# A change to a kernel

A Trainium2 kernel in raw Bass. Each change is traced through the code before it is run; then its result is given, and at the end why.

## The inputs

From the reference program:

~~~python
D_MODEL = 1024
BATCH = 1
SEQ = 256
DEPTH = 1
N_MIXERS = 4
EPS = 1e-6
CONV_WIDTH = 31
HGRN_EXPAND = 128
HGRN_HEADS = D_MODEL // HGRN_EXPAND
HGRN_CHUNK = 64
POOL_WINDOWS = (2, 4, 8, 16)
POOL_GROUPS = len(POOL_WINDOWS)
POOL_DIM = D_MODEL // POOL_GROUPS
SB_HEADS = 16
SB_HEAD_DIM = D_MODEL // SB_HEADS
SB_BLOCK = 128
MOE_GROUPS = 4
MOE_EXPERTS_PER_GROUP = 8
MOE_EXPERTS = MOE_GROUPS * MOE_EXPERTS_PER_GROUP
MOE_TOP_K = 2
MOE_HIDDEN = D_MODEL // 2
MOE_BLOCK = 128
DEPTH_2 = 2
N_A = DEPTH_2 // 2
N_B = DEPTH_2 - N_A
H_A = 16
NOPE_A = 64
ROPE_A = 32
V_A = 64
Q_LORA = 768
KV_LORA = 256
WIDTH_A = H_A * V_A
QBLOCK = 128
H_B = 16
HD_B = 64
WIDTH_B = H_B * HD_B
MOBA_BLOCK = 256
MOBA_TOPK = 3
QCHUNK = 8
THETA = 10000.0
LN_EPS = 1e-5
RMS_EPS = 1e-6
ALPHA = (2 * DEPTH_2) ** 0.25
BETA = (8 * DEPTH_2) ** (-0.25)
_drawn_inputs = setup_inputs
def setup_inputs(seed=0):
    out = dict(first_inputs(seed))
    for name, value in second_inputs(seed + 1).items():
        if name != "x":
            out[name + "_2"] = value
    return out
def setup_inputs(seed=0):
    import zlib
    import numpy as np
    out = dict(_drawn_inputs(seed))
    spreads = {}
    factors = {'ada_b': 3.007,
     'norm_mix_g': 5.403,
     'conv_b_in': 8.0,
     'conv_b_dw': 7.356,
     'conv_ln_g': 4.909,
     'conv_ln_b': 6.692,
     'moe_b_rg': 8.0,
     'moe_b_re': 8.0,
     'mla_q_norm_2': 8.0,
     'mla_kv_norm_2': 8.0}
    for name, (base, spread) in spreads.items():
        noise = np.random.default_rng([zlib.crc32(name.encode()), seed]).standard_normal(out[name].shape)
        drawn = base * np.exp(spread * noise) if base else spread * noise
        out[name] = __import__('jax').numpy.asarray(drawn.astype(out[name].dtype))
    for name, factor in factors.items():
        out[name] = (out[name] * factor).astype(out[name].dtype)
    return out
~~~

## The kernel

This version passes the check below. Parts that the changes do not touch are left out, as marked.

~~~python
from contextlib import ExitStack
import numpy as np
import concourse.bass as bass
from concourse import mybir
ALU = mybir.AluOpType
ACT = mybir.ActivationFunctionType
F32 = mybir.dt.float32
I32 = mybir.dt.int32
AX = mybir.AxisListType
P = 128
T = 256
NT = T // P
D = 1024
KD = D // P
TAPS = 31
EXPERTS = 32
GROUPS = 4
PER_GROUP = EXPERTS // GROUPS
CHOICES = GROUPS + EXPERTS
HIDDEN = 512
KF = HIDDEN // P
SLOTS_A = 2 * T
WIN = 64
PADDED = SLOTS_A + WIN
NOWHERE = SLOTS_A
BIG = 1e30
EPS = 1e-6
LN_EPS = 1e-5
ALPHA = 4 ** 0.25
HEADS = 16
NOPE, ROPE = 64, 32
QK = NOPE + ROPE
HD = 64
KQ = 768 // P
KKV = 256 // P
SCALE_A = QK ** -0.5
SCALE_B = HD ** -0.5
SLOT = 4096
RING = 9
RING_C = 7
BODY = 3
LOOPS = EXPERTS // BODY
PEELED = EXPERTS - LOOPS * BODY
PE_TAPS = (3, 3, 3, 3, 3, 3, 3, 5)
POOL_TAPS = (8, 8, 8, 8, 8, 8, 8, 6)
PRODUCTS = 3
LAST = KD - 1
PE_ORDER = (0, 1, 2, 3, 4, 5, LAST, 6)
DIAGS = 8
SPLIT = 640
ROWS_AT = 13
GATES_AT = 13
C_IDENT, C_ONES = 0, P
R_STRICT, R_IOTA = 0, P
R_IOTA32 = R_IOTA
R_IOTA2 = P + SLOTS_A
R_COLS = 2 * P + SLOTS_A
A_MASK, A_COS, A_SIN = 0, T, 2 * T
A_COLS = 3 * T
B_COLS = 2 * T
VECTORS = [("ada_b", 48), ("conv_b_in", 16), ("norm_mix_g", 8), ("norm_ffn_g", 8), ("final_g", 8),
           ("conv_b_dw", 8), ("conv_ln_g", 8), ("conv_ln_b", 8), ("c", 8), ("mla_q_norm_2", 6),
           ("mla_kv_norm_2", 2), ("ln_g_2", 16), ("ln_b_2", 16), ("conv_w_dw", TAPS * KD)]
COL = {}
_at = 0
for _name, _n in VECTORS:
    COL[_name] = _at
    _at += _n
PAR = _at
def two_blocks(nc, A, out):
    with ExitStack() as ctx:
        def sb(name, shape, dt=F32):
            return ctx.enter_context(nc.sbuf_tensor(name, shape, dt))
        sems = {}
        def sem(name):
            if name not in sems:
                sems[name] = ctx.enter_context(nc.semaphore(name))
            return sems[name]
        R0 = RING * SLOT
        R = R0 + KD * T
        arena = sb("arena", [P, R + 13312])
        consts = sb("consts", [P, 2 * P])
        par = sb("par", [P, PAR])
        mod = sb("mod", [P, 48])
        der = sb("der", [P, 40])
        brow = sb("brow", [1, GROUPS + EXPERTS])
        table = sb("table", [1, 4 * EXPERTS + 4], I32)
        ps = [ctx.enter_context(nc.psum_tensor(f"bank{i}", [P, 512], F32)) for i in range(8)]
        def area(off, k, n):
            return arena[:, off:off + k * n].rearrange("p (k n) -> p k n", k=k)
        ident = consts[:, C_IDENT:C_IDENT + P]
        ones = consts[:, C_ONES:C_ONES + P]
        def col(name, j=0):
            return par[:, COL[name] + j:COL[name] + j + 1]
        a1, a2 = der[:, 8:16], der[:, 16:24]
# ... lines 96 to 98 left out
        sq = area(R + 2048, KD, T)
# ... lines 100 to 145 left out
        turned = area((RING_C + 1) * SLOT + 2048, KD, T)
        x_rows = area(R, NT, D)
        affine = area((RING_C + 1) * SLOT, 4, D)
        stats = area(R + 12312, NT, 20)
        def slot(s, k=KD, n=512):
            return arena[:, s * SLOT:s * SLOT + k * n].rearrange("p (k n) -> p k n", k=k)
        use, fills, reads = {}, [0] * 8, [0] * 8
        def plan(name, b, readers=1, counted=1):
            use[name] = (b, fills[b], reads[b], reads[b] + readers)
            fills[b] += counted
            reads[b] += readers
        plan("ms1", 3)
        for i in range(4):
            plan(("ada", i), i % 2)
            plan(("mod", i), 2)
        for j in range(KD):
            plan(("glu_a", j), 2 * (j % 2))
            plan(("glu_g", j), 2 * (j % 2) + 1)
        for j in range(KD):
            plan(("conv", j), 4 + j % 4, counted=0)
        plan("late", 0, counted=0)
        for i, b in ((4, 1), (6, 2), (8, 3)):
            plan(("ada", i), b)
            plan(("mod", i), b)
        plan("mean1", 4, readers=0)
        plan("var1", 5)
        for j in range(KD):
            plan(("proj1", j), j % 4)
        plan("ms2", 7)
        plan(("ada", 10), 6)
        plan(("mod", 10), 6)
        plan("logit_rows", 4)
        plan("logit", 5)
        for t in range(NT):
            for half in range(2):
                plan(("h2tok", t, half), 2 * t + half)
        plan("rank", 4, 1)
        for j in range(KD):
            plan(("gather", j), j % 4)
        BEFORE_EXPERTS = list(reads)
        for n in range(4):
            plan(("acc", n), 4 + n, readers=2, counted=0)
        plan("ms3", 7)
# ... lines 189 to 203 left out
        for layer in (0, 1):
# ... lines 205 to 226 left out
            for t in range(NT):
                for half in range(2):
                    if layer == 0:
                        plan(("back", t, half), 4 + 2 * t + half, readers=4)
        def may_fill(pe, name):
            b, _, before, _ = use[name]
            if before:
                pe.wait_ge(sem(f"bank{b}_read"), before)
            return ps[b]
        def filled(eng, name):
            b, n, _, _ = use[name]
            eng.wait_ge(sem(f"bank{b}_full"), n + 1)
            return ps[b]
        def full(name):
            return sem(f"bank{use[name][0]}_full")
        def read(name):
            return sem(f"bank{use[name][0]}_read")
        def moved(eng, name):
            b, _, _, after = use[name]
            eng.wait_ge(sem(f"bank{b}_read"), after)
        def partly_moved(eng, name, n):
            b, _, before, _ = use[name]
            eng.wait_ge(sem(f"bank{b}_read"), before + n)
        def adds_before(m):
            j = next(c for c in range(KD) if m < sum(POOL_TAPS[:c + 1]))
            return m - j if m > sum(POOL_TAPS[:j]) else m - j + 1
        def adds_through(j):
            return sum(POOL_TAPS[:j + 1]) - (j + 1)
        def rows_of(i):
            return sq[:, 0:2, :].rearrange("p j n -> p (j n)") if i == 10 else ada_rows
        def whole(s, n=SLOT):
            return arena[:, s * SLOT:s * SLOT + n]
        chunks = []
        def chunk(name, s, parts, last):
            chunks.append((name, s, parts, last))
        order = [("ada", i) for i in range(4)] + [("glu", i) for i in range(4)] \
# ... lines 263 to 271 left out
        CHUNKS_A = len(chunks)
        assert CHUNKS_A % RING == 0
        def next_c():
            return (RING_C - 1 + len(chunks) - CHUNKS_A) % RING_C
# ... lines 276 to 301 left out
        for i, (name, s, parts, _) in enumerate(chunks):
            if i == CHUNKS_A:
                EXPERT_BASE = list(count)
# ... lines 305 to 309 left out
        def arrived(eng, name):
            eng.wait_ge(sem(f"slot{place[name]}"), landed[name])
            return place[name]
# ... lines 313 to 315 left out
        GU_BANK, Y_BANK, T_BANK = ps[0], ps[1], ps[2]
        ACC = ps[4:8]
        C_T = BODY
        expert_w = [A["w_expert_gate"], A["w_expert_up"], A["w_expert_down"]]
        def overflow(eng):
            eng.wait_ge(sem("table_ready"), 1)
            most = eng.value_load(table[0:1, EXPERTS:EXPERTS + 1], min_val=0, max_val=T)
            return most > WIN
        S_P1, S_P2, S_W1, S_W2 = 1000, 1002, 1004, 1006
        block = ctx.enter_context(nc.Block())
        @block.sync
        def _(sp):
            def load(i):
                _, s, parts, _ = chunks[i]
                for dst, src in parts:
                    sp.dma_start(dst, src).then_inc(sem(f"slot{s}"), 16)
            for i in range(CHUNKS_A):
                if i >= RING:
                    filled(sp, chunks[i - RING][3])
                if chunks[i][0] == ("ada", 3):
                    half = SLOT // 2
                    s = chunks[i][1]
                    sp.dma_start(whole(s, half), A["w_ada"][3][:, 0:half]).then_inc(sem("ada_half"), 16)
                    sp.dma_start(arena[:, s * SLOT + half:(s + 1) * SLOT], A["w_ada"][3][:, half:SLOT]) \
                        .then_inc(sem(f"slot{s}"), 16)
                else:
                    load(i)
                if chunks[i][0] == ("ada", 1):
                    sp.dma_start(arena[:, R0:R], A["x_columns"]).then_inc(sem("x_in"), 16)
            def load_matrix(e, b, m):
                s = 3 * b + m
                src = expert_w[m][bass.ds(e, 1)].rearrange("e p n -> p (e n)")
                sp.dma_start(whole(s), src).then_inc(sem(f"slot{s}"), 16)
            for e in range(BODY):
                for m in range(3):
                    filled(sp, chunks[CHUNKS_A - RING + 3 * e + m][3])
                    load_matrix(e, e, m)
            def refill(e, b, freed_gate_up, freed_down):
                sp.wait_ge(gu_full, freed_gate_up)
                load_matrix(e + BODY, b, 0)
                load_matrix(e + BODY, b, 1)
                if freed_down is not None:
                    sp.wait_ge(y_full, freed_down)
                    load_matrix(e + (BODY - 1), (b - 1) % BODY, 2)
            for b in range(BODY):
                refill(b, b, b + 1, b or None)
            with sp.Fori(1, LOOPS - 1) as it:
                for b in range(BODY):
                    refill(it * BODY + b, b, it * BODY + (b + 1), it * BODY + b)
# ... lines 365 to 369 left out
            with sp.If(overflow(sp)):
# ... lines 371 to 376 left out
                sp.wait_ge(sem("over_done"), 3 * EXPERTS + 1)
            for i in range(CHUNKS_A, len(chunks)):
                n = i - CHUNKS_A
                s = chunks[i][1]
                if n >= RING_C:
                    filled(sp, chunks[i - RING_C][3])
                elif s == RING_C - 1:
                    sp.wait_ge(gu_full, LOOPS * BODY)
# ... lines 385 to 400 left out
        def _(pool):
# ... lines 402 to 425 left out
            pool.wait_ge(sem("diag_used"), made)
            pool.wait_ge(sem("pool_added"), adds_through(LAST))
            pool.wait_ge(sem("h2_ready"), KD)
            pool.memset(xg[:, :, SLOTS_A:PADDED], 0.0).then_inc(sem("pad_ready"), 1)
# ... lines 430 to 466 left out
            def scale_probs(n):
                pool.wait_ge(sem("sum_inverse"), n + 1)
                b = n % 4
                pool.tensor_scalar(prob[:, b, 0:P], prob[:, b, 0:P], srec[:, b, 0:1], 0.0, ALU.mult, ALU.add)
                pool.tensor_scalar(prob[:, b, P:3 * P], prob[:, b, P:3 * P], srec[:, b, 1:2], 0.0,
                                   ALU.mult, ALU.add).then_inc(sem("probs_ready"), 1)
# ... lines 473 to 503 left out
        def _(act):
            act.dma_start(par[:, :], A["vectors"]).then_inc(sem("par_in"), 16)
            act.dma_start(consts[:, :], A["k_base"]).then_inc(sem("consts_in"), 16)
            act.dma_start(brow[:, :], A["router_bias"]).then_inc(sem("router_in"), 16)
            def norm_std(name, n, eps):
                bank = filled(act, name)
                to = std if name in ("ms1", "var1", "ms2") else std2
                act.activation(to, bank[:, 0:T], ACT.Sqrt, bias=eps, scale=1.0 / n).then_inc(read(name), 1)
            act.wait_ge(sem("par_in"), 16)
            act.activation(cact[:, :, :], par[:, COL["c"]:COL["c"] + 8].unsqueeze(2).broadcast_to((P, KD, 32)),
                           ACT.Silu).then_inc(sem("c_ready"), 1)
            act.wait_ge(sem("x_in"), 16)
            for j in range(KD):
                act.activation(sq[:, j, :], xT[:, j, :], ACT.Square).then_inc(sem("squared0"), 1)
            def ada_row(i, at, n):
                bank = filled(act, ("ada", i))
                act.activation(rows_of(i)[:, at * P:(at + n) * P], bank[:, 0:n * P], ACT.Copy) \
                    .then_inc(read(("ada", i)), 1)
            ada_row(0, 0, 1)
            act.wait_ge(sem("eps_ready"), 2)
            norm_std("ms1", D, eps6)
            for i in (1, 2):
                ada_row(i, i, 1)
            for i in range(4):
                if i == 3:
                    ada_row(3, 3, 1)
                act.wait_ge(sem("a1_ready"), i + 1)
                act.activation(h[:, 2 * i, :], h[:, 2 * i, :], ACT.Identity, bias=mod[:, 2 * i:2 * i + 1],
                               scale=a1[:, 2 * i:2 * i + 1]).then_inc(sem("h_even"), 1)
            def sigmoid(j):
                bank = filled(act, ("glu_g", j))
                if j >= 4:
                    moved(act, ("glu_a", j - 4))
                act.activation(sg[:, j % 4, :], bank[:, 0:T], ACT.Sigmoid, bias=col("conv_b_in", KD + j)) \
                    .then_inc(read(("glu_g", j)), 1)
            def convolved(j):
                act.wait_ge(sem("sums_used"), j + 1)
                bank = ps[use[("conv", j)][0]]
                act.activation(y[:, j, :], bank[:, 0:T], ACT.Copy).then_inc(read(("conv", j)), 1)
            made = [0]
            def products(j, first, last):
                moved(act, ("glu_a", j))
                for i in range(first, min(last, POOL_TAPS[j])):
                    w, m = PE_TAPS[j] + i, made[0]
                    if m >= PRODUCTS:
                        act.wait_ge(sem("pool_added"), adds_before(m - PRODUCTS))
                    act.activation(product[:, m % PRODUCTS, :], u[:, j, w:w + T], ACT.Copy,
                                   scale=col("conv_w_dw", w * KD + j)).then_inc(sem("product_ready"), 1)
                    made[0] += 1
            sigmoid(0)
            for j in range(KD):
                products(j, 0, 4)
                if j < KD - 1:
                    sigmoid(j + 1)
                products(j, 4, 8)
                if j >= 2 and j < KD - 1:
                    convolved(j - 2)
            ada_row(4, 0, 2)
            convolved(5)
            ada_row(6, 2, 2)
            convolved(6)
            act.wait_ge(sem("sums_used"), KD)
            bank = ps[use["late"][0]]
            act.activation(y[:, LAST, :], bank[:, 0:T], ACT.Copy).then_inc(read("late"), 1)
            for j in range(KD):
                act.wait_ge(sem("centred1"), j + 1)
                act.activation(sq[:, j, :], y[:, j, :], ACT.Square).then_inc(sem("squared1"), 1)
            norm_std("var1", D, eps6)
            filled(act, ("mod", 4))
            ada_row(8, 0, 2)
            for j in range(KD):
                act.wait_ge(sem("normed1"), j + 1)
                act.activation(h[:, j, :], y[:, j, :], ACT.Silu, bias=col("conv_ln_b", j)) \
                    .then_inc(sem("act_ready"), 1)
            for j in range(KD):
                moved(act, ("proj1", j))
                act.activation(sq[:, j, :], xT[:, j, :], ACT.Square).then_inc(sem("squared2"), 1)
                if j == 0:
                    act.dma_start(rc, A["k_route"]).then_inc(sem("route_in"), 16)
                    act.dma_start(arena[:, R + 8704:R + 8704 + KD * CHOICES], A["w_router"][0]) \
                        .then_inc(sem("router_in"), 16)
            norm_std("ms2", D, eps6)
            for j in range(KD):
                act.wait_ge(sem("h2_scaled"), j + 1)
                act.activation(h2[:, j, :], scaled[:, j, :], ACT.Identity, bias=mod[:, 24 + j:25 + j]) \
                    .then_inc(sem("h2_ready"), 1)
            for t in range(NT):
                for half in range(2):
                    name = ("h2tok", t, half)
                    bank = filled(act, name)
                    act.activation(h2_tok[:, t, half * 512:(half + 1) * 512], bank[:, :], ACT.Copy) \
                        .then_inc(read(name), 1)
            filled(act, ("mod", 6))
            ada_row(10, 2, 2)
            act.wait_ge(sem("group_shifted"), 1)
            act.activation(small[:, 80:88], small[:, 80:88], ACT.Exp).then_inc(sem("group_exp"), 1)
# ... lines 600 to 604 left out
            def silu(full_sem, n, done):
                act.wait_ge(full_sem, n)
                act.activation(silu_g, GU_BANK[WIN:2 * WIN, :], ACT.Silu).then_inc(done, 1)
            def move_turned(full_sem, n, b, done):
                act.wait_ge(full_sem, n)
                act.activation(turned_e[b], T_BANK[:, :], ACT.Copy).then_inc(done, 1)
# ... lines 611 to 685 left out
            def out_norm(layer):
                for t in range(NT):
                    act.wait_ge(sem("moments_ready"), NT * layer + t + 1)
                    act.activation(stats[:, t, 14:15], stats[:, t, 13:14], ACT.Sqrt, bias=eps5) \
                        .then_inc(sem("row_deviation"), 1)
            def turned_back(t):
                name = ("back", t, 0)
                bank = filled(act, name)
                for j in range(KD // 2):
                    act.activation(xT[:, j, t * P:(t + 1) * P], bank[:, j * P:(j + 1) * P], ACT.Identity,
                                   bias=col("ln_b_2", j), scale=col("ln_g_2", j)).then_inc(read(name), 1)
# ... lines 697 to 719 left out
        def _(pe):
            pe.sem_inc(t_full, C_T)
            pe.wait_ge(sem("consts_in"), 16)
            def total(name, src, tiles, ready):
                bank = may_fill(pe, name)
                for k in range(tiles):
                    ready(k)
                    mm = pe.matmul(bank[:, 0:T], ones, src[:, k, :], start=(k == 0), stop=(k == tiles - 1))
                mm.then_inc(full(name), 1)
            def project(name, w, lo, m, rhs, k0=0, n=T, at=0, part=0, tiles=KD, done=True, ready=None):
                bank = ps[use[name][0]]
                for k in range(tiles):
                    if ready:
                        ready(k)
                    mm = pe.matmul(bank[part:part + m, at:at + n], w[:, k, lo:lo + m], rhs[:, k0 + k, :],
                                   start=(k == 0), stop=(k == tiles - 1))
                if done:
                    mm.then_inc(full(name), 1)
            def ada(first, n):
                pe.wait_ge(sem("c_ready"), 1)
                bank = may_fill(pe, ("ada", first))
                for i in range(n):
                    if first == 3:
                        pe.wait_ge(sem("ada_half"), 16)
                        w = slot(place["ada", 3])
                    else:
                        w = slot(arrived(pe, ("ada", first + i)))
                    for k in range(KD):
                        if first == 3 and k == KD // 2:
                            arrived(pe, ("ada", 3))
                        for c in range(4):
                            mm = pe.matmul(bank[32 * c:32 * c + 32, i * P:(i + 1) * P], cact[:, k, :],
                                           w[:, k, c * P:(c + 1) * P], start=(k == 0), stop=(k == KD - 1),
                                           skip_group_check=True)
                mm.then_inc(full(("ada", first)), 1)
            def ada_columns(first, at, n, to):
                bank = may_fill(pe, ("mod", first))
                moved(pe, ("ada", first))
                for i in range(n):
                    mm = pe.transpose(bank[:, to + i * P:to + (i + 1) * P],
                                      rows_of(first)[:, (at + i) * P:(at + i + 1) * P], ident)
                mm.then_inc(full(("mod", first)), 1)
            for b in range(4, 8):
                pe.matmul(ps[b][:, 0:T], ones, consts[:, 0:T], start=True, stop=True).then_inc(sem("primed"), 1)
            ada(0, 1)
            ada(1, 1)
            ada_columns(0, 0, 1, 0)
            total("ms1", sq, KD, lambda k: pe.wait_ge(sem("squared0"), k + 1))
            ada(2, 1)
            ada_columns(1, 1, 1, 0)
            ada_columns(2, 2, 1, 0)
            ada(3, 1)
            ada_columns(3, 3, 1, 0)
            def glu(j):
                w = slot(arrived(pe, ("glu", j // 2)))
                may_fill(pe, ("glu_a", j))
                project(("glu_a", j), w, (j % 2) * P, P, h,
                        ready=(lambda k: pe.wait_ge(sem("h_odd" if k % 2 else "h_even"), k // 2 + 1))
                        if j == 0 else None)
                may_fill(pe, ("glu_g", j))
                project(("glu_g", j), w, 256 + (j % 2) * P, P, h)
            made = [0]
            def convolve(j):
                n = PE_TAPS[j]
                if j == LAST:
                    to = may_fill(pe, "late")[:, 0:T]
                else:
                    to = ps[use[("conv", j)][0]][:, 0:T]
                    pe.wait_ge(sem("chain_odd" if j % 2 else "chain_even"), j // 2 + 1)
                pe.wait_ge(sem("u_edge"), 1)
                moved(pe, ("glu_a", j))
                for w in range(n):
                    pe.wait_ge(sem("diag_ready"), made[0] + 1)
                    mm = pe.matmul(to, diag[:, made[0] % DIAGS, :], u[:, j, w:w + T],
                                   start=(j == LAST and w == 0), stop=False, skip_group_check=True)
                    mm.then_inc(sem("diag_used"), 1)
                    made[0] += 1
                if j < LAST:
                    add_sum(j)
            def add_sum(j):
                to = ps[use["late" if j == LAST else ("conv", j)][0]][:, 0:T]
                pe.wait_ge(sem("pool_added"), adds_through(j))
                pe.matmul(to, ident, pool_sum[:, j % 2, :], start=False, stop=True, skip_group_check=True) \
                    .then_inc(sem("sums_used"), 1)
            for j in range(4):
                glu(j)
            for j in range(4):
                convolve(j)
                glu(4 + j)
            convolve(4)
            ada(4, 2)
            convolve(5)
            ada_columns(4, 0, 2, 2 * P)
            ada(6, 2)
            convolve(LAST)
            ada_columns(6, 2, 2, 2 * P)
            convolve(6)
            add_sum(LAST)
            total("mean1", y, KD, lambda k: moved(pe, ("conv", k)))
            total("var1", sq, KD, lambda k: pe.wait_ge(sem("squared1"), k + 1))
            ada(8, 2)
            ada_columns(8, 0, 2, 2 * P)
            for n in range(2):
                w = slot(arrived(pe, ("proj1", n)))
                for j in range(4 * n, 4 * n + 4):
                    may_fill(pe, ("proj1", j))
                    project(("proj1", j), w, (j % 4) * P, P, h,
                            ready=(lambda k: pe.wait_ge(sem("act_ready"), k + 1)) if j == 0 else None)
            total("ms2", sq, KD, lambda k: pe.wait_ge(sem("squared2"), k + 1))
            pe.wait_ge(sem("router_in"), 32)
            bank = may_fill(pe, "logit_rows")
            for k in range(KD):
                pe.wait_ge(sem("h2_ready"), k + 1)
                pe.matmul(bank[0:CHOICES, 0:T], wr[:, k, :], h2[:, k, :], start=(k == 0), stop=False)
            for t in range(NT):
                mm = pe.matmul(bank[0:CHOICES, t * P:(t + 1) * P], brow[0:1, :], ones[0:1, :],
                               start=False, stop=(t == NT - 1))
            mm.then_inc(full("logit_rows"), 1)
            def token_major(t, half):
                name = ("h2tok", t, half)
                bank = may_fill(pe, name)
                for j in range(4):
                    mm = pe.transpose(bank[:, j * P:(j + 1) * P], h2[:, 4 * half + j, t * P:(t + 1) * P], ident)
                mm.then_inc(full(name), 1)
            token_major(0, 0)
            bank = may_fill(pe, "logit")
            moved(pe, "logit_rows")
            for t in range(NT):
                mm = pe.transpose(bank[:, t * 64:t * 64 + CHOICES], logit_rows[:, t * P:(t + 1) * P],
                                  ident[0:CHOICES, 0:CHOICES])
            mm.then_inc(full("logit"), 1)
            token_major(0, 1)
            token_major(1, 0)
            token_major(1, 1)
            ada(10, 2)
            ada_columns(10, 2, 2, 2 * P)
            pe.wait_ge(sem("chosen"), 1)
            pe.wait_ge(sem("route_in"), 16)
            bank = may_fill(pe, "rank")
            strict = rc[:, R_STRICT:R_STRICT + P]
            picked = small[:, 384:448].rearrange("p (t e) -> p t e", t=NT)
            pe.matmul(bank[:, 0:32], strict, picked[:, 0, :], start=True, stop=True)
            pe.matmul(bank[:, 32:64], ones, picked[:, 0, :], start=True, stop=False)
            pe.matmul(bank[:, 32:64], strict, picked[:, 1, :], start=False, stop=True)
            pe.matmul(bank[:, 64:96], ones, picked[:, 0, :], start=True, stop=False)
            pe.matmul(bank[:, 64:96], ones, picked[:, 1, :], start=False, stop=True).then_inc(full("rank"), 1)
            for j in range(KD):
                name = ("gather", j)
                bank = may_fill(pe, name)
                for t in range(NT):
                    pe.wait_ge(sem("sel_ready"), t + 1)
                    moved(pe, ("h2tok", t, j // 4))
                    mm = pe.matmul(bank[:, :], h2_tok[:, t, j * P:(j + 1) * P], sel[:, t, :],
                                   start=(t == 0), stop=(t == NT - 1))
                mm.then_inc(full(name), 1)
            for b in range(8):
                if BEFORE_EXPERTS[b]:
                    pe.wait_ge(sem(f"bank{b}_read"), BEFORE_EXPERTS[b])
            def gate_up(b, wu, wg):
                for k in range(KD):
                    for half, w in ((0, wu), (1, wg)):
                        mm = pe.matmul(GU_BANK[half * WIN:(half + 1) * WIN, :], xw[b][:, k, :], w[:, k, :],
                                       start=(k == 0), stop=(k == KD - 1), skip_group_check=True)
                return mm
            def turn(b):
                for t in range(NT):
                    lo = KF * WIN + t * P
                    pe.transpose(T_BANK[:, lo:lo + P], weighted[b][:, t, :], ident)
                for f in range(KF):
                    mm = pe.transpose(T_BANK[:, f * WIN:(f + 1) * WIN], hid[:, f * P:(f + 1) * P],
                                      ident[0:WIN, 0:WIN])
                return mm
            def down(b, w):
                for f in range(KF):
                    for half in range(2):
                        mm = pe.matmul(Y_BANK[half * WIN:(half + 1) * WIN, :], hid_t[b][:, f, :],
                                       w[:, f, half * 512:(half + 1) * 512], start=(f == 0), stop=(f == KF - 1),
                                       skip_group_check=True)
                return mm
            def combine(b, first=False):
                for j in range(4):
                    for half in range(2):
                        rows_ = slice(half * WIN, (half + 1) * WIN)
                        mm = pe.matmul(ACC[2 * half + j // 2][:, (j % 2) * T:(j % 2 + 1) * T],
                                       y_e[rows_, j * P:(j + 1) * P], comb[b][rows_, :],
                                       start=(first and j % 2 == 0), stop=False, skip_group_check=True)
                return mm
            def begin(e, b, uses, first=False):
                pe.wait_ge(win_ready, e + 1)
                pe.wait_ge(sem(f"slot{3 * b}"), uses(3 * b, 0))
                pe.wait_ge(sem(f"slot{3 * b + 1}"), uses(3 * b + 1, 0))
                if not first:
                    pe.wait_ge(hid_ready, e)
                gate_up(b, slot(3 * b + 1), slot(3 * b)).then_inc(gu_full, 1)
            def finish(e, b, uses, second=False, third=False):
                b1, b2 = (b - 1) % BODY, (b - 2) % BODY
                pe.wait_ge(hid_ready, e)
                turn(b1).then_inc(t_full, 1)
                if not second:
                    pe.wait_ge(y_moved, e - 1)
                    combine(b2, first=third)
                pe.wait_ge(sem(f"slot{3 * b1 + 2}"), uses(3 * b1 + 2, -1 if b == 0 else 0))
                pe.wait_ge(t_moved, e)
                down(b1, slot(3 * b1 + 2, KF, D)).then_inc(y_full, 1)
            def last_uses(s, back):
                return (LOOPS + 1 + back) * 16 + EXPERT_BASE[s]
# ... lines 926 to 941 left out
            with pe.If(more):
                with pe.Fori(0, EXPERTS) as e:
                    pe.wait_ge(sem("over_in"), e * 48 + 48)
                    for r in range(3):
# ... lines 946 to 953 left out
                        combine(0).then_inc(sem("over_done"), 1)
            total("ms3", sq2, KD, lambda k: pe.wait_ge(sem("squared3"), k + 1))
            for n in range(2):
                w = slot(arrived(pe, ("cq", n)))
                for j in range(4 * n, 4 * n + 4):
                    may_fill(pe, ("cq", j))
                    project(("cq", j), w, (j % 4) * P, P, xT,
                            ready=(lambda k: pe.wait_ge(sem("x_normed"), k + 1)) if j == 0 else None)
            total("msq", sq2, KQ, lambda k: pe.wait_ge(sem("squared5"), k + 1))
            bank = may_fill(pe, "mskv")
            for k in range(KKV):
                pe.wait_ge(sem("squared5"), KQ + k + 1)
                mm = pe.matmul(bank[:, 0:T], ones, sq2[:, KQ + k, :], start=(k == 0), stop=(k == KKV - 1))
            mm.then_inc(full("mskv"), 1)
            pe.wait_ge(sem("wrope_in"), 16)
            may_fill(pe, "krope")
# ... lines 970 to 976 left out
            for t in range(NT):
                for n in range(2):
                    name = ("v1", t, n)
                    bank = may_fill(pe, name)
                    for k in range(KKV):
                        pe.wait_ge(sem("latent_ready"), KQ + k + 1)
                        mm = pe.matmul(bank[:, :].rearrange("p (h c) -> p h c", c=HD), cq[:, KQ + k, t * P:(t + 1) * P], wv[:, k, 8 * n:8 * n + 8, NOPE:P],
                                       start=(k == 0), stop=(k == KKV - 1))
                    mm.then_inc(full(name), 1)
            def pairs(name, w, heads, lo, rhs, k0, tiles):
                bank = may_fill(pe, name)
                for c in range(2):
                    for k in range(tiles):
                        for half in range(2):
                            mm = pe.matmul(bank[half * NOPE:(half + 1) * NOPE, c * T:(c + 1) * T],
                                           w[:, k, heads + 2 * c + half, lo:lo + NOPE], rhs[:, k0 + k, :],
                                           start=(k == 0), stop=(k == tiles - 1), skip_group_check=True)
                mm.then_inc(full(name), 1)
            for g in range(HEADS // 4):
                pairs(("kn", g), wv, 4 * g, 0, cq, KQ, KKV)
            for g in range(HEADS // 4):
# ... lines 998 to 1001 left out
                for k in range(KQ):
                    for c in range(4):
                        mm = pe.matmul(bank[ROPE * c:ROPE * (c + 1), 0:T], w[:, k, c, NOPE:QK], cq[:, k, :],
                                       start=(k == 0), stop=(k == KQ - 1), skip_group_check=True)
                mm.then_inc(full(name), 1)
            def more_gates(layer, w, i):
                tile = i // 3
                name = ("gates", layer, tile // 2)
                bank = may_fill(pe, name) if i % 6 == 0 else ps[use[name][0]]
                for k in range(3 * (i % 3), min(3 * (i % 3) + 3, KD)):
                    mm = pe.matmul(bank[:, (tile % 2) * T:(tile % 2 + 1) * T], w[:, k, tile * P:(tile + 1) * P],
                                   xT[:, k, :], start=(k == 0), stop=(k == KD - 1), skip_group_check=True)
                if i % 6 == 5:
                    mm.then_inc(full(name), 1)
            def attention(layer, q_of, k_of, ready, w):
                for i in range(HEADS + 3):
                    if i < HEADS:
# ... lines 1019 to 1023 left out
                        pe.matmul(bank[:, P:3 * P], q[:, P:T], k[:, 0:T], start=True, stop=True) \
                            .then_inc(full(name), 1)
                    if i < 12:
                        more_gates(layer, w, i)
                    if 0 <= i - 2 < HEADS:
# ... lines 1029 to 1032 left out
                        for c in range(3):
                            mm = pe.transpose(bank[:, c * P:(c + 1) * P], prob[:, n % 4, c * P:(c + 1) * P], ident)
                        mm.then_inc(full(name), 1)
                    if i >= 3:
                        n = i - 3
# ... lines 1038 to 1045 left out
                        if n % 2:
                            mm.then_inc(full(name), 1)
                    if layer == 0 and 0 <= i - ROWS_AT < 2 * NT:
                        t, half = divmod(i - ROWS_AT, 2)
                        name = ("rows", t, half)
                        bank = may_fill(pe, name)
                        for j in range(4):
                            mm = pe.transpose(bank[:, j * P:(j + 1) * P], xT[:, 4 * half + j, t * P:(t + 1) * P], ident)
                        mm.then_inc(full(name), 1)
            def out_layer(layer):
                ws = [slot(arrived(pe, ("wo", layer, half))) for half in range(2)]
                for t in range(NT):
                    for half in range(2):
                        name = ("out", layer, t, half)
                        bank = may_fill(pe, name)
                        for k in range(KD):
                            if t == half == 0:
                                moved(pe, ("o", layer, k))
                            mm = pe.matmul(bank[:, :], o[:, k, t * P:(t + 1) * P], ws[half][:, k, :],
                                           start=(k == 0), stop=(k == KD - 1))
                        mm.then_inc(full(name), 1)
                        if layer == 0 and t == 1:
                            turn_back(half)
            def turn_back(t):
                pe.wait_ge(sem("row_normed"), t + 1)
                for half in range(2):
                    name = ("back", t, half)
                    bank = may_fill(pe, name)
                    for j in range(4):
                        mm = pe.transpose(bank[:, j * P:(j + 1) * P],
                                          x_rows[:, t, (4 * half + j) * P:(4 * half + j + 1) * P], ident)
                    mm.then_inc(full(name), 1)
            def ready_a(i):
                if i == 0:
                    pe.wait_ge(sem("krope_spread"), 1)
                    for g in range(HEADS // 4):
                        moved(pe, ("kn", g))
                    pe.wait_ge(sem("mla_in"), 16)
                    for t in range(NT):
                        for n in range(2):
                            moved(pe, ("v1", t, n))
                moved(pe, ("qn", i // 4))
                pe.wait_ge(sem("q_ready"), i // 4 + 1)
# ... lines 1089 to 1091 left out
            def layer_ready(k):
                for t in range(NT):
                    partly_moved(pe, ("back", t, k // 4), k % 4 + 1)
            for n, kind in enumerate(("kv", "in")):
# ... lines 1096 to 1101 left out
                if n == 0:
                    ws = [slot(arrived(pe, (kind, 2))), slot(arrived(pe, (kind, 3)))]
                    for t in range(NT):
                        for half in range(2):
                            name = ("v2", t, half)
                            bank = may_fill(pe, name)
                            for k in range(KD):
                                mm = pe.matmul(bank[:, :], xT[:, k, t * P:(t + 1) * P], ws[half][:, k, :],
                                               start=(k == 0), stop=(k == KD - 1))
                            mm.then_inc(full(name), 1)
                else:
                    w = slot(arrived(pe, (kind, 2)))
# ... lines 1114 to 1116 left out
            def ready_b(i):
                if i == 0:
                    for t in range(NT):
                        for n in range(2):
                            moved(pe, ("v2", t, n))
                pe.wait_ge(sem("turned"), KD + i // 2 + 1)
# ... lines 1123 to 1127 left out
        def _(dve):
            steps = [0]
            def then(ins):
                steps[0] += 1
                ins.then_inc(sem("vector_step"), 1)
                dve.wait_ge(sem("vector_step"), steps[0])
            rstd_count = [0]
            def inverse(name, parked):
                moved(dve, name)
                dve.reciprocal(parked, std if name in ("ms1", "var1", "ms2") else std2) \
                    .then_inc(sem("rstd_ready"), 1)
                rstd_count[0] += 1
                dve.wait_ge(sem("rstd_ready"), rstd_count[0])
                return parked
            def rstd_of(name):
                return inverse(name, ps[use[name][0]][:, T:2 * T])
# ... lines 1144 to 1151 left out
            def by_side(a, i):
                return a[:, 0:16].rearrange("p (s j) -> p s j", s=2)[:, :, 2 * i:2 * i + 2]
            for i in range(4):
                bank = filled(dve, ("mod", i))
                dve.tensor_tensor(by_side(mod, i),
                                  bank[:, 0:P].rearrange("p (s j n) -> p s j n", s=2, j=2)[:, :, :, 0],
                                  by_side(par, i), ALU.add).then_inc(read(("mod", i)), 1)
                moved(dve, ("mod", i))
                at = slice(2 * i, 2 * i + 2)
# ... lines 1161 to 1166 left out
                dve.tensor_scalar(h[:, j, :], h[:, j, :], a1[:, j:j + 1], mod[:, j:j + 1], ALU.mult, ALU.add) \
                    .then_inc(sem("h_odd"), 1)
            def modulation(i):
                bank = filled(dve, ("mod", i))
                dve.tensor_tensor(mod[:, 4 * i:4 * i + 8],
                                  bank[:, 2 * P:4 * P].rearrange("p (c n) -> p c n", c=8)[:, :, 0],
                                  par[:, 4 * i:4 * i + 8], ALU.add).then_inc(read(("mod", i)), 1)
                moved(dve, ("mod", i))
            def merge_glu(j):
                bank = filled(dve, ("glu_a", j))
                moved(dve, ("glu_g", j))
                dve.scalar_tensor_tensor(out=u[:, j, TAPS - 1:], in0=bank[:, 0:T], scalar=col("conv_b_in", j),
                                         in1=sg[:, j % 4, :], op0=ALU.add, op1=ALU.mult) \
                    .then_inc(read(("glu_a", j)), 1)
            taps_done = [0, 0]
            def tap(j, i):
                to, w, side = ps[use[("conv", j)][0]][:, 0:T], PE_TAPS[j] + POOL_TAPS[j] + i, j % 2
                done = sem("tap_odd" if side else "tap_even")
                if i == 0:
                    moved(dve, ("glu_a", j))
                    dve.wait_ge(sem("primed"), 4)
                    if j >= 4:
                        moved(dve, ("conv", j - 4))
                    ins = dve.tensor_scalar(to, u[:, j, w:w + T], col("conv_w_dw", w * KD + j), col("conv_b_dw", j),
                                            ALU.mult, ALU.add)
# ... lines 1192 to 1200 left out
            FIRST_TAPS = 10
# ... lines 1202 to 1206 left out
                    if j < KD:
                        tap(j, i)
                    if j and PE_TAPS[j - 1] + POOL_TAPS[j - 1] + FIRST_TAPS + i < TAPS:
                        tap(j - 1, FIRST_TAPS + i)
            moved(dve, "late")
            dve.wait_ge(sem("chain_odd"), LAST // 2 + 1)
            bank = ps[use[("conv", LAST)][0]]
            dve.tensor_tensor(y[:, LAST, :], bank[:, 0:T], y[:, LAST, :], ALU.add) \
                .then_inc(read(("conv", LAST)), 1)
            modulation(4)
            modulation(6)
            bank = filled(dve, "mean1")
            for j in range(KD):
                moved(dve, ("conv", j))
                dve.scalar_tensor_tensor(out=y[:, j, :], in0=bank[:, 0:T], scalar=-1.0 / D, in1=y[:, j, :],
                                         op0=ALU.mult, op1=ALU.add).then_inc(sem("centred1"), 1)
            dve.wait_ge(sem("centred1"), KD)
            rstd = rstd_of("var1")
            for j in range(KD):
                dve.scalar_tensor_tensor(out=y[:, j, :], in0=y[:, j, :], scalar=col("conv_ln_g", j), in1=rstd,
                                         op0=ALU.mult, op1=ALU.mult).then_inc(sem("normed1"), 1)
            modulation(8)
            then(dve.scalar_tensor_tensor(out=a2, in0=mod[:, 32:40], scalar=1.0,
                                          in1=par[:, COL["norm_ffn_g"]:COL["norm_ffn_g"] + 8],
                                          op0=ALU.add, op1=ALU.mult))
            for j in range(KD):
                bank = filled(dve, ("proj1", j))
                dve.scalar_tensor_tensor(out=xT[:, j, :], in0=bank[:, 0:T], scalar=mod[:, 16 + j:17 + j],
                                         in1=xT[:, j, :], op0=ALU.mult, op1=ALU.add) \
                    .then_inc(read(("proj1", j)), 1)
            rstd = rstd_of("ms2")
            for j in range(KD):
                moved(dve, ("proj1", j))
                dve.scalar_tensor_tensor(out=scaled[:, j, :], in0=xT[:, j, :], scalar=a2[:, j:j + 1], in1=rstd,
                                         op0=ALU.mult, op1=ALU.mult).then_inc(sem("h2_scaled"), 1)
            def tmp(at, n, e):
                return small[:, at:at + n * e].rearrange("p (t e) -> p t e", t=n)
            def wide(a, n):
                return a.unsqueeze(2).broadcast_to((P, NT, n))
            iota32 = rc[:, R_IOTA32:R_IOTA32 + EXPERTS]
            bank = filled(dve, "logit_rows")
            dve.tensor_copy(logit_rows, bank[0:CHOICES, 0:T]).then_inc(read("logit_rows"), 1)
            bank = filled(dve, "logit")
            dve.wait_ge(sem("route_in"), 16)
            logit = tmp(0, NT, CHOICES)
            dve.tensor_copy(logit, bank[:, 0:128].rearrange("p (t e) -> p t e", t=NT)[:, :, 0:CHOICES]) \
                .then_inc(read("logit"), 1)
            moved(dve, "logit")
            gmax, m1, m2, mn = small[:, 72:74], small[:, 74:76], small[:, 76:78], small[:, 78:80]
            def first_max(values, n, most, flags, cand, picked):
                then(dve.tensor_reduce(most, values, AX.X, ALU.max))
                then(dve.tensor_tensor(flags, values, wide(most, n), ALU.is_equal))
                for t in range(NT):
                    ins = dve.scalar_tensor_tensor(out=cand[:, t, :], in0=flags[:, t, :], scalar=-64.0,
                                                   in1=iota32[:, 0:n], op0=ALU.mult, op1=ALU.add)
                    if t < NT - 1:
                        ins.then_inc(sem("first_half"), 1)
                        first[0] += 1
                then(ins)
                dve.wait_ge(sem("first_half"), first[0])
                then(dve.tensor_reduce(mn, cand, AX.X, ALU.min))
                then(dve.tensor_tensor(picked, cand, wide(mn, n), ALU.is_equal))
            first = [0]
            flags, cand = tmp(128, NT, 32), tmp(192, NT, 32)
            oh1, oh2, picked, em = tmp(256, NT, 32), tmp(320, NT, 32), tmp(384, NT, 32), tmp(448, NT, 32)
# ... lines 1272 to 1345 left out
            def gated(done):
                dve.tensor_tensor(hid, GU_BANK[0:WIN, :], silu_g, ALU.mult).then_inc(done, 1)
            def move_result(done):
                dve.tensor_copy(y_e, Y_BANK[:, :]).then_inc(done, 1)
# ... lines 1350 to 1453 left out
            def merge(layer, p):
                name = ("o", layer, p)
                bank = filled(dve, name)
                moved(dve, ("gate", layer, p) if p < 4 else ("gates", layer, (p - 4) // 2))
                dve.tensor_tensor(o[:, p, :], bank[:, 0:T], gate[:, p, :], ALU.mult).then_inc(read(name), 1)
# ... lines 1459 to 1518 left out
def tiles(w, n):
    k = w.shape[0] // P
    return w.reshape(k, P, w.shape[1] // n, n).transpose(2, 1, 0, 3).reshape(-1, P, k * n)
# ... lines 1522 to 1524 left out
    ada = a["ada_w"][0]
    sides = ada[:, 0:2 * D].reshape(D, 2, 4, 2 * P).transpose(0, 2, 1, 3).reshape(D, 2 * D)
    ada = np.concatenate([sides, ada[:, 2 * D:]], 1)
# ... lines 1528 to 1553 left out
def shape_constants():
# ... lines 1555 to 1560 left out
    def tables(dim):
        inv = np.float32(10000.0) ** (-np.arange(0, dim, 2, dtype=np.float32) / np.float32(dim))
        ang = np.arange(T, dtype=np.float32)[None, :] * inv.astype(np.float32)[:, None]
        ang = np.concatenate([ang, ang], 0)
        return np.cos(ang), np.sin(ang)
# ... lines 1566 to 1569 left out
    mla[:, A_COS:A_COS + T] = np.tile(cos, (P // ROPE, 1))
    mla[:, A_SIN:A_SIN + T] = np.tile(sin * sign, (P // ROPE, 1))
    cos, sin = tables(HD)
    away = np.where(np.arange(HD) < HD // 2, 1.0, -1.0)[:, None]
    moba = np.concatenate([np.tile(cos, (2, 1)), np.tile(sin * away, (2, 1))], 1)
    return {"k_base": base, "k_route": route, "k_mla": mla, "k_moba": moba}
def kernel(**inputs):
# ... lines 1577 to 1583 left out
    for name, a in given.items():
        arrays[f"in_{name}"] = a
        A[name] = nc.dram_tensor(f"in_{name}", a.shape, mybir.dt.from_np(a.dtype), kind="ExternalInput").ap()
    out = nc.dram_tensor("out_0", (1, T, D), F32, kind="ExternalOutput").ap()
# ... lines 1588 to 1591 left out
~~~

## The check

Each version is built for the chip and then run in the instruction-level simulator with its race detector on. The run must end, and the outputs must be finite and agree with the reference within bounds. A version can fail by a data race, a semaphore race, a deadlock, NaN or inf, wrong values, a read of memory that it has not written, or a refusal by the build. The simulator fills memory that was never written with NaN and refuses most reads of bytes that still belong to an earlier tile.

## Change 1, to the kernel above

~~~diff
--- before.py
+++ after.py
@@ -45,7 +45,7 @@
 POOL_TAPS = (8, 8, 8, 8, 8, 8, 8, 6)
 PRODUCTS = 3
 LAST = KD - 1
-PE_ORDER = (0, 1, 2, 3, 4, 5, LAST, 6)
+PE_ORDER = (0, 1, 2, 3, 4, LAST, 5, 6)
 DIAGS = 8
 SPLIT = 640
 ROWS_AT = 13
@@ -164,7 +164,7 @@
         for j in range(KD):
             plan(("conv", j), 4 + j % 4, counted=0)
         plan("late", 0, counted=0)
-        for i, b in ((4, 1), (6, 2), (8, 3)):
+        for i, b in ((4, 1), (6, 2), (8, 6)):
             plan(("ada", i), b)
             plan(("mod", i), b)
         plan("mean1", 4, readers=0)
@@ -340,7 +340,7 @@
                         .then_inc(sem(f"slot{s}"), 16)
                 else:
                     load(i)
-                if chunks[i][0] == ("ada", 1):
+                if chunks[i][0] == ("ada", 0):
                     sp.dma_start(arena[:, R0:R], A["x_columns"]).then_inc(sem("x_in"), 16)
             def load_matrix(e, b, m):
                 s = 3 * b + m
@@ -555,12 +555,13 @@
                 products(j, 0, 4)
                 if j < KD - 1:
                     sigmoid(j + 1)
+                else:
+                    ada_row(4, 0, 2)
                 products(j, 4, 8)
                 if j >= 2 and j < KD - 1:
                     convolved(j - 2)
-            ada_row(4, 0, 2)
+            ada_row(6, 2, 2)
             convolved(5)
-            ada_row(6, 2, 2)
             convolved(6)
             act.wait_ge(sem("sums_used"), KD)
             bank = ps[use["late"][0]]
@@ -569,12 +570,12 @@
                 act.wait_ge(sem("centred1"), j + 1)
                 act.activation(sq[:, j, :], y[:, j, :], ACT.Square).then_inc(sem("squared1"), 1)
             norm_std("var1", D, eps6)
-            filled(act, ("mod", 4))
-            ada_row(8, 0, 2)
             for j in range(KD):
                 act.wait_ge(sem("normed1"), j + 1)
                 act.activation(h[:, j, :], y[:, j, :], ACT.Silu, bias=col("conv_ln_b", j)) \
                     .then_inc(sem("act_ready"), 1)
+            filled(act, ("mod", 4))
+            ada_row(8, 0, 2)
             for j in range(KD):
                 moved(act, ("proj1", j))
                 act.activation(sq[:, j, :], xT[:, j, :], ACT.Square).then_inc(sem("squared2"), 1)
@@ -762,9 +763,9 @@
             for b in range(4, 8):
                 pe.matmul(ps[b][:, 0:T], ones, consts[:, 0:T], start=True, stop=True).then_inc(sem("primed"), 1)
             ada(0, 1)
+            total("ms1", sq, KD, lambda k: pe.wait_ge(sem("squared0"), k + 1))
             ada(1, 1)
             ada_columns(0, 0, 1, 0)
-            total("ms1", sq, KD, lambda k: pe.wait_ge(sem("squared0"), k + 1))
             ada(2, 1)
             ada_columns(1, 1, 1, 0)
             ada_columns(2, 2, 1, 0)
@@ -806,25 +807,37 @@
             for j in range(4):
                 convolve(j)
                 glu(4 + j)
+            mean = use["mean1"][0]
+            def add_to_mean(first, last):
+                for k in range(first, last):
+                    moved(pe, ("conv", k))
+                    if k == 0:
+                        may_fill(pe, "mean1")
+                    mm = pe.matmul(ps[mean][:, 0:T], ones, y[:, k, :], start=(k == 0), stop=(k == KD - 1))
+                if last == KD:
+                    mm.then_inc(full("mean1"), 1)
             convolve(4)
             ada(4, 2)
-            convolve(5)
+            convolve(LAST)
             ada_columns(4, 0, 2, 2 * P)
             ada(6, 2)
-            convolve(LAST)
+            add_to_mean(0, 4)
+            convolve(5)
             ada_columns(6, 2, 2, 2 * P)
+            add_to_mean(4, 6)
             convolve(6)
             add_sum(LAST)
-            total("mean1", y, KD, lambda k: moved(pe, ("conv", k)))
+            add_to_mean(6, KD)
             total("var1", sq, KD, lambda k: pe.wait_ge(sem("squared1"), k + 1))
             ada(8, 2)
-            ada_columns(8, 0, 2, 2 * P)
             for n in range(2):
                 w = slot(arrived(pe, ("proj1", n)))
                 for j in range(4 * n, 4 * n + 4):
                     may_fill(pe, ("proj1", j))
                     project(("proj1", j), w, (j % 4) * P, P, h,
                             ready=(lambda k: pe.wait_ge(sem("act_ready"), k + 1)) if j == 0 else None)
+                if n == 0:
+                    ada_columns(8, 0, 2, 2 * P)
             total("ms2", sq, KD, lambda k: pe.wait_ge(sem("squared2"), k + 1))
             pe.wait_ge(sem("router_in"), 32)
             bank = may_fill(pe, "logit_rows")
@@ -1225,15 +1238,16 @@
             for j in range(KD):
                 dve.scalar_tensor_tensor(out=y[:, j, :], in0=y[:, j, :], scalar=col("conv_ln_g", j), in1=rstd,
                                          op0=ALU.mult, op1=ALU.mult).then_inc(sem("normed1"), 1)
-            modulation(8)
-            then(dve.scalar_tensor_tensor(out=a2, in0=mod[:, 32:40], scalar=1.0,
-                                          in1=par[:, COL["norm_ffn_g"]:COL["norm_ffn_g"] + 8],
-                                          op0=ALU.add, op1=ALU.mult))
             for j in range(KD):
                 bank = filled(dve, ("proj1", j))
                 dve.scalar_tensor_tensor(out=xT[:, j, :], in0=bank[:, 0:T], scalar=mod[:, 16 + j:17 + j],
                                          in1=xT[:, j, :], op0=ALU.mult, op1=ALU.add) \
                     .then_inc(read(("proj1", j)), 1)
+                if j == 4:
+                    modulation(8)
+                    then(dve.scalar_tensor_tensor(out=a2, in0=mod[:, 32:40], scalar=1.0,
+                                                  in1=par[:, COL["norm_ffn_g"]:COL["norm_ffn_g"] + 8],
+                                                  op0=ALU.add, op1=ALU.mult))
             rstd = rstd_of("ms2")
             for j in range(KD):
                 moved(dve, ("proj1", j))
~~~

### Trace

1. The diff in order.
- `PE_ORDER`: LAST (7) moves ahead of 5; this touches the `diag` ring of 8.
- `plan`: ada/mod 8 move from bank 3 to bank 6.
- sync: the `x_in` DMA is issued after chunk ("ada", 0) instead of ("ada", 1).
- ScalarE: `ada_row(4, 0, 2)` goes between `products(7, 0, 4)` and `products(7, 4, 8)`; `ada_row(6, 2, 2)` goes before `convolved(5)`.
- ScalarE: `filled(("mod", 4))` and `ada_row(8)` follow the eight Silus into `h`.
- TensorE: `total("ms1")` moves before `ada(1, 1)`.
- TensorE: the tail becomes convolve(4), ada(4), convolve(7), columns(4), ada(6), mean 0..3, convolve(5), columns(6), mean 4..5, convolve(6), add_sum(7), mean 6..7.
- TensorE: `ada_columns(8)` moves between the two proj1 halves.
- VectorE: `modulation(8)` and `a2` move to after proj1 j=4.

2. x load. `x_in` still receives one 16-increment, and ScalarE waits for 16. Slots for chunks below RING need no release. This closes.

3. Early `ms1`. The total waits on `squared0` up to 8, which ScalarE issues before `ada_row(0, 0, 1)`. `ada(0, 1)` precedes the total on TensorE, and the squares need only `x_in`. Bank 3 is first used by ms1. No cycle exists here.

4. Bank 6 for ada 8. Its earlier readers are conv 2 and conv 6, so `may_fill` waits for `bank6_read` = 2. ScalarE's `convolved(6)` supplies the second increment before the squares. The counted fills on bank 6 up to the experts are ada 8, mod 8, ada 10 and mod 10, in that order in both plan and code. proj1 uses banks 0 to 3. Counts agree.

5. Late ada 8. TensorE runs proj1 0..3, then waits for `ada_row(8)`. ScalarE reaches that row after eight Silus, which need only `normed1`; VectorE issues `normed1` before the proj1 merges. VectorE reads mod 8 after proj1 j=4. TensorE fills j=4 after columns(8), needing bank 0 released by merge j=0. `mod[:, 16 + j]` comes from `modulation(4)`, which also ran before. `a2` is first used after ms2. No cycle here.

6. `sums_used` order. `add_sum` is called for 0,1,2,3,4,5,6,7, since `convolve(LAST)` does not call it. `convolved(5)` needs 6 and `convolved(6)` needs 7. The numbers still match.

7. Mean in pieces. `may_fill("mean1")` needs `bank4_read` = 2, from `convolved(0)` and `convolved(4)`. The latter is in ScalarE's trip j=6 and needs `sums_used` 5, given by `convolve(4)`. Pieces 4..5 need `convolved(5)`, which comes after `ada_row(6)`; TensorE issues ada(6) earlier. The start clears bank 4 only, whose conv results have been copied out. By itself this closes.

8. Can ScalarE reach `ada_row(4)` before TensorE needs it? TensorE's `ada_columns(4, 0, 2, 2 * P)` does `moved(pe, ("ada", 4))`, whose increment comes from `ada_row(4, 0, 2)`. On ScalarE this now follows `products(7, 0, 4)`.
Seven earlier trips made 7 * 8 = 56 products, so these four are m = 56, 57, 58, 59. Each waits for `pool_added` at `adds_before(m - 3)`:
- m=56: m-3=53, c=6, 53 > 48, so 53 - 6 = 47.
- m=57: 54 gives 48.
- m=58: 55 gives 49.
- m=59: 56 gives c=7; 56 > 56 is false, so 56 - 7 + 1 = 50.
`adds_through(6)` is 56 - 7 = 49. The 50th add is therefore the first add of channel tile 7, the one combining products 56 and 57.

9. What does the 50th add need? The pool's add loop is left out, but its result is visible: TensorE reads `pool_sum[:, j % 2, :]`. Tile 7 uses half 1, as does tile 5. The slot formulas show that the first add frees both product slots 56 and 57, so the accumulator is not a product slot; the printed accumulator is `pool_sum`. Writing half 1 for tile 7 requires `add_sum(5)` to have read it, meaning `sums_used` at 6.
Does the passing version contain such an order by another route? There, product 59 waits on neither ada 4 nor `sums_used`, `convolved(4)` needs only 5, and glu 7 is issued before `convolve(4)`. Likely a pool wait on `sums_used` keeps half 1 safe under the race detector. Its exact line is unseen.

10. Where does `sums_used` reach 6 now? `add_sum(5)` is at the end of `convolve(5)`, which TensorE issues after `ada_columns(4)`. The old order had `convolve(5)` before `ada_columns(4)`, so the count reached 6 without ScalarE's row. The cycle is now:
- TensorE waits in `ada_columns(4)` for `ada_row(4)`.
- ScalarE waits at product 59 for `pool_added` 50.
- Pool waits to write half 1 until `sums_used` is 6.
- `sums_used` 6 comes from `convolve(5)`, behind the waiting TensorE instruction.
The Trainium skill's PSUM page states that matmuls start and complete in program order and that the ScalarE queue is strict FIFO, so neither engine can pass its wait.

11. Could `convolve(LAST)` let something go? It signals only `diag_used`; its `late` bank is read by ScalarE behind `sums_used` 8. VectorE cannot raise `sums_used` either. The third product slot lets m=58 through, because 49 adds suffice, but m=59 is the fourth product of the tile and needs a slot back. The cycle stays closed.

12. Diag order. TensorE consumes 0,1,2,3,4,7,5,6, the new `PE_ORDER`. Tile 7 takes 5 diagonals, within the ring of 8. This is consistent if the unseen pool loop follows `PE_ORDER`, and does not free step 10.

13. Weighing. The bank move, split mean and late modulation hold. The moved `ada_row(4)` together with `convolve(5)` behind `ada_columns(4)` makes a cycle on every schedule. The one unseen link is the pool's wait before reusing `pool_sum`; without it the overwrite of half 1 would be a data race instead, but the passing version needs that wait. The forecast is a deadlock.

Verdict before the run: it deadlocks (chance of passing: 6 in 100).

### Result

The version deadlocked.

~~~text
DeadlockException: Deadlock detected!
simulate(): machine quiescent with 7 timeline(s) still parked — deadlock:
  Core 0: PE waits for ACT, ACT waits for PL, PL waits for PE.
  The program has branches, so an instruction said to be still to come may never run.
  Core 0: PE is stuck at I-2131 (EventSemaphore, just before kernel.py:760): bank1_read (Sem144) is 6 and must be >= 7. ACT I-1134 (Activation, kernel.py:520) would add 1, but comes 1 instruction after I-1132, where ACT is stuck; 44 more instructions would add to it.
  Core 0: ACT is stuck at I-1132 (Activation, kernel.py:550): pool_added (Sem137) is 49 and must be >= 50. PL I-460 (TensorTensor, kernel.py:423) would add 1, but comes 1 instruction after I-459, where PL is stuck; 4 more instructions would add to it.
  Core 0: PL is stuck at I-459 (EventSemaphore, just before kernel.py:423): sums_used (Sem139) is 5 and must be >= 6. PE I-2221 (Matmult, kernel.py:803) would add 1, but comes 78 instructions after I-2131, where PE is stuck; 2 more instructions would add to it.
  Core 0: SP is stuck at I-84 (DMACopy, kernel.py:348): bank2_full (Sem122) is 8 and must be >= 9. PE I-2201 (Matmult, kernel.py:752) would add 1, but comes 67 instructions after I-2131, where PE is stuck; 37 more instructions would add to it.
  Core 0: DVE is stuck at I-4875 (EventSemaphore, just before kernel.py:1227): bank0_read (Sem143) is 6 and must be >= 7. ACT I-1147 (Activation, kernel.py:568) would add 1, but comes 8 instructions after I-1132, where ACT is stuck; 43 more instructions would add to it.
~~~

## Trying a fix

Steps 8 to 10 found this fault. TensorE waits for `bank1_read` 7, which `ada_row(4, 0, 2)` supplies; ScalarE stands before it at product 59 for `pool_added` 50; the pool waits for `sums_used` 6, due from `convolve(5)`. The row must precede tile 7's products.

~~~diff
--- before.py
+++ after.py
@@ -553,9 +553,9 @@
             sigmoid(0)
             for j in range(KD):
+                if j == LAST:
+                    ada_row(4, 0, 2)
                 products(j, 0, 4)
                 if j < KD - 1:
                     sigmoid(j + 1)
-                else:
-                    ada_row(4, 0, 2)
                 products(j, 4, 8)
                 if j >= 2 and j < KD - 1:
~~~

`ada_row(4, 0, 2)` then waits only for `ada(4)`, issued after `convolve(4)`, whose sum ScalarE has already copied. TensorE can pass `ada_columns(4)`, `ada(6)` and means 0 to 3, reach `convolve(5)` and raise `sums_used` to 6. No count changes. The risks are the unseen pool order, if tile 5's diagonals came after tile 7's adds, and an unseen overlap of `ada_rows`. Both look unlikely; a pass is expected. Chance of passing: 83 in 100.

The patched version passed the check.

The pass confirms that the patched order clears the cycle, with all hunks together; it was not run on a chip. It cures the fault. "The row must precede tile 7's products" is too strong: products 56 to 58 need only 49 adds. They now wait behind the row too, an overlap given up. Moving `convolve(5)` before `ada_columns(4)` would also break the cycle by the printed lines, but it was not run. The forecast guessed at the pool's order and `ada_rows`; the pass shows no harm there.

## Why change 1 failed

The deciding rule, from the code and the message, is that no wait before an increment may depend on that increment. Before the change `ada_row(4, 0, 2)` also followed the products, but `convolve(5)` preceded `ada_columns(4)`, which protected it. The Trainium skill's PSUM page gives strict FIFO for ScalarE and program order for matmuls, so a chip would hang too (not run).

The trace in hindsight. The forecast was right. Steps 8, 9 and 10 decided it, and they hold. Step 13 gives the move of `ada_row(4)` a share in the cycle that it does not have: in its old place the row stood behind all of tile 7's products, product 59 among them, so putting `convolve(5)` behind `ada_columns(4)` closes the cycle with or without that move.

Step 9 rested on the left-out pool loop. It inferred the wait on `sums_used` from the reuse of `pool_sum[:, j % 2, :]`, and the message confirms it. The same result settles step 13's alternative of a data race, since the wait is there.

Step 12 also left the pool's use of `PE_ORDER` open. The failing run stopped before `convolve(5)` and does not settle it, but the patched version, which keeps the new order, passes. That pass also supports the bank move, the split mean and the later `modulation(8)`, found sound in steps 4, 5 and 7, though no run tested them alone.

To carry over. When an evacuation copy stands behind slot-limited products, and either the copy or the work of the engine that waits for it is reordered, compute the semaphore value each product ahead of the copy needs. Then follow it through the third engine to see whether its supplier now sits behind the wait for that copy.
